# A change to a kernel

A Trainium2 kernel in Tile. Each change is traced through the code before it is run; then its result is given, and at the end why.

## The inputs

From the reference program:

~~~python
D_MODEL = 1024
BATCH = 1
SEQ = 1024
DEPTH = 1
CHUNK = 64
N_MEM = 256
EPS = 1e-6
SB_HEADS = 8
SB_HEAD_DIM = 64
SB_WIDTH = SB_HEADS * SB_HEAD_DIM
SB_Q_BLOCK = 128
GDN_HEADS = 4
GDN_HEAD_DIM = 128
GDN_WIDTH = GDN_HEADS * GDN_HEAD_DIM
CONV_WIDTH = 4
X_HEADS = 4
X_HEAD_DIM = D_MODEL // X_HEADS
PEER_HEADS = 8
PEER_KEYS = 128
PEER_EXPERTS = PEER_KEYS * PEER_KEYS
PEER_TOPK = 16
PEER_QDIM = 256
PEER_TOKEN_BLOCK = 128
IN_SPLIT_SIZES = (SB_WIDTH, SB_WIDTH, SB_WIDTH, GDN_WIDTH, GDN_WIDTH, GDN_WIDTH, GDN_WIDTH,
                  GDN_HEADS, GDN_HEADS, D_MODEL, D_MODEL)
IN_COLS = 3 * SB_WIDTH + 4 * GDN_WIDTH + 2 * GDN_HEADS + 2 * D_MODEL
kernel_name = "hybrid_stickbreak_gdn_peer_block"
_drawn_inputs = setup_inputs
def setup_inputs(seed: int = 0) -> dict:
    key = jax.random.key(seed)
    ks = jax.random.split(key, 24)
    f32 = jnp.float32
    def nrm(k, shape, scale):
        return jax.random.normal(k, shape, f32) * scale
    def gain(k, shape):
        return 1.0 + 0.02 * jax.random.normal(k, shape, f32)
    L, D = DEPTH, D_MODEL
    a_log = jnp.log(jax.random.uniform(ks[5], (L, GDN_HEADS), f32, 1.0, 16.0))
    dt = jnp.exp(jax.random.uniform(ks[6], (L, GDN_HEADS), f32, math.log(1e-3), math.log(1e-1)))
    dt_bias = dt + jnp.log(-jnp.expm1(-dt))
    return {
        "x": nrm(ks[0], (BATCH, SEQ, D), 1.0),
        "mem": nrm(ks[1], (BATCH, N_MEM, D), 1.0),
        "g_mix": gain(ks[2], (L, D)),
        "w_in": nrm(ks[3], (L, D, IN_COLS), D ** -0.5),
        "gdn_conv": nrm(ks[4], (L, CONV_WIDTH, 3 * GDN_WIDTH), CONV_WIDTH ** -0.5),
        "gdn_a_log": a_log,
        "gdn_dt_bias": dt_bias,
        "gdn_norm_g": gain(ks[7], (L, GDN_HEAD_DIM)),
        "w_sb_up": nrm(ks[8], (L, SB_WIDTH, D), SB_WIDTH ** -0.5),
        "w_gdn_up": nrm(ks[9], (L, GDN_WIDTH, D), GDN_WIDTH ** -0.5),
        "w_mix_out": nrm(ks[10], (L, D, D), D ** -0.5),
        "g_cross": gain(ks[11], (L, D)),
        "g_mem": gain(ks[12], (L, D)),
        "w_cq": nrm(ks[13], (L, D, D), D ** -0.5),
        "w_ckv": nrm(ks[14], (L, D, 2 * D), D ** -0.5),
        "w_co": nrm(ks[15], (L, D, D), D ** -0.5),
        "g_peer": gain(ks[16], (L, D)),
        "w_pq": nrm(ks[17], (L, D, PEER_HEADS * PEER_QDIM), D ** -0.5),
        "peer_subkeys": nrm(ks[18], (L, PEER_HEADS, 2, PEER_KEYS, PEER_QDIM // 2), (PEER_QDIM // 2) ** -0.5),
        "peer_u": nrm(ks[19], (L, PEER_EXPERTS, D), D ** -0.5),
        "peer_v": nrm(ks[20], (L, PEER_EXPERTS, D), PEER_HEADS ** -0.5),
        "g_final": gain(ks[21], (D,)),
    }
def setup_inputs(seed=0):
    import zlib
    import numpy as np
    out = dict(_drawn_inputs(seed))
    spreads = {}
    factors = {'gdn_norm_g': 3.811, 'g_cross': 7.562, 'g_mem': 6.01, 'g_final': 7.535, 'g_peer': 8.0}
    for name, (base, spread) in spreads.items():
        noise = np.random.default_rng([zlib.crc32(name.encode()), seed]).standard_normal(out[name].shape)
        drawn = base * np.exp(spread * noise) if base else spread * noise
        out[name] = __import__('jax').numpy.asarray(drawn.astype(out[name].dtype))
    for name, factor in factors.items():
        out[name] = (out[name] * factor).astype(out[name].dtype)
    return out
~~~

## The kernel

This version passes the check below. Parts that the changes do not touch are left out, as marked.

~~~python
# ... lines 1 to 4 stand in the diff
from concourse._compat import with_exitstack
F32 = mybir.dt.float32
F32R = mybir.dt.float32r
BF = mybir.dt.bfloat16
I32 = mybir.dt.int32
U32 = mybir.dt.uint32
U16 = mybir.dt.uint16
AF = mybir.ActivationFunctionType
OP = mybir.AluOpType
AX = mybir.AxisListType
PSUM = bass.MemoryType.PSUM
DRAM = bass.MemoryType.DRAM
P = 128
D = 1024
SEQ = 1024
NMEM = 256
GROUPS = ((0, 256), (256, 384), (640, 384))
NDENSE = 1
TMAX = max(n for _, n in GROUPS)
KD = D // P
# ... lines 25 to 32 stand in the diff
                 dt_bias, gdn_g, w_sb, w_gdn, w_mix, w_cq, w_ckv, w_co, w_pq, subk, peer_u, peer_v, peer_ut,
                 g_final, out):
    nc = tc.nc
    act, vec, pe, pool, sp = nc.scalar, nc.vector, nc.tensor, nc.gpsimd, nc.sync
    def open_pool(name, bufs=1, space=None, side=None, where=ctx):
        kw = {}
        if space is not None:
            kw["space"] = space
        if side is not None:
            kw["side"] = side
        return where.enter_context(tc.tile_pool(name=name, bufs=bufs, **kw))
    dram = open_pool("dram", space=DRAM)
    const = open_pool("const")
    wp = open_pool("wp", 2)
    gp = open_pool("gp", 1)
    pp = open_pool("pp", 2, PSUM)
    pz = open_pool("pz", 2, PSUM)
    pa = open_pool("pa", 2, PSUM)
    px = open_pool("px", 2, PSUM)
    def copy(o, i, scale=1.0):
        return act.activation(o, i, AF.Copy, scale=scale)
    def func(o, i, f, **kw):
        return act.activation(o, i, f, **kw)
    def stt(o, a, s, b, op0, op1):
        return vec.scalar_tensor_tensor(out=o, in0=a, scalar=s, in1=b, op0=op0, op1=op1)
    def split(hi, lo, src, scale=1.0):
        copy(hi, src, scale)
        if scale == 1.0:
            vec.tensor_sub(lo, src, hi)
        else:
            stt(lo, src, scale, hi, OP.mult, OP.subtract)
    def sigmoid(o, i):
        func(o, i, AF.Exp, scale=-1.0)
        func(o, o, AF.Ln, bias=1.0)
        func(o, o, AF.Exp, scale=-1.0)
    def rsqrt(o, i):
        func(o, i, AF.Ln, bias=epsc)
        func(o, o, AF.Exp, scale=-0.5)
    def acc_keep(o, lhsT, rhs, start):
        pe.matmul(o, lhsT=lhsT, rhs=rhs, start=start, stop=True, skip_group_check=True)
    def z_tile():
        return pz.tile([P, 512], F32, name="z")
    def a_tile():
        return pa.tile([P, 512], F32, name="acc")
    def j_tile():
# ... lines 78 to 83 stand in the diff
    gn = const.tile([P, 4, KD], F32, name="gn")
    sp.dma_start(gn, gains)
    sl = const.tile([4, 4, P], F32, name="sl")
    sp.dma_start(sl, sel)
    cv = const.tile([P, 12, 4], F32, name="cv")
    sp.dma_start(cv, conv)
    gg = const.tile([P, 1], F32, name="gg")
    sp.dma_start(gg, gdn_g)
    ab = const.tile([4, 2], F32, name="ab")
    sp.dma_start(ab[:, 0:1], a_log)
# ... lines 94 to 104 left out
    func(neg_a, ab[:, 0:1], AF.Exp)
    vec.tensor_scalar(neg_a, neg_a, -1.0, None, op0=OP.mult)
    idb = const.tile([P, P], BF, name="idb")
    vec.tensor_copy(idb, ident)
    mk = const.tile([P, 2, P], BF, name="mk")
    vec.tensor_copy(mk, cs[:, C_SB:C_SB + 2])
    trir = const.tile([P, 2, P], F32R, name="trir")
    vec.tensor_copy(trir, cs[:, C_TRI:C_TRI + 2])
    io16 = const.tile([P, 16], BF, name="io16")
    pool.iota(io16, pattern=[[1, 16]], base=0, channel_multiplier=0, allow_small_or_imprecise_dtypes=True)
    state = [const.tile([P, 4, P], F32, name=f"state{i}") for i in range(2)]
# ... lines 116 to 123 stand in the diff
    mv_sc = dram.tile([P, 2, D], F32, name="mv_sc")
    gate_sc = dram.tile([len(GROUPS), 20, P, TMAX], F32, name="gate_sc")
    xn_sc = dram.tile([SEQ, D], F32, name="xn_sc")
    xr_sc = dram.tile([SEQ, D], F32, name="xr_sc")
    id_sc = dram.tile([SEQ, NSLOT], I32, name="id_sc")
    it_sc = dram.tile([SEQ // P, NSLOT, P], I32, name="it_sc")
    gt_sc = dram.tile([SEQ, NSLOT], F32, name="gt_sc")
    g_sc = dram.tile([P, P, TMAX], F32, name="g_sc")
    def norm_t(hi, lo, tmp, xs, gi, n, keep=None):
        ps = a_tile()[:, :n]
        for k in range(KD):
            sq = tmp.tile([P, n], F32, name="sq")
            func(sq, xs(k), AF.Square)
            pe.matmul(ps, lhsT=cs[:, C_MEAN], rhs=sq, start=k == 0, stop=k == KD - 1)
        rs = tmp.tile([P, n], F32, name="rs", bufs=1)
        rsqrt(rs, ps)
        for k in range(KD):
            y = tmp.tile([P, n], F32, name="sq") if keep is None else keep[:, k]
            stt(y, xs(k), gn[:, gi, k:k + 1], rs, OP.mult, OP.mult)
# ... lines 143 to 149 left out
    def proj(w, col0, ncol, hi, lo, n, kt=KD):
        wv = w.rearrange("(k p) c -> p k c", p=P)
        for c in range(0, ncol, P):
            raw = wp.tile([P, KD, P], F32, name="raw", bufs=3)
# ... lines 154 to 159 left out
            yield c // P, ps
    def memory_kv():
        with ExitStack() as es:
            mp = open_pool("mp", 1, where=es)
            tmp = open_pool("mt", 2, where=es)
            mt = mp.tile([P, KD, NMEM], F32, name="mt")
            sp.dma_start(mt, mem_t.rearrange("(k p) m -> p k m", p=P))
            hi, lo = mp.tile([P, KD, NMEM], F32R, name="mhi"), mp.tile([P, KD, NMEM], F32R, name="mlo")
            norm_t(hi, lo, tmp, lambda k: mt[:, k], 2, NMEM)
            mv = mp.tile([P, 2, D], F32, name="mt")
            for i, ps in proj(w_ckv, 0, 2 * D, hi, lo, NMEM):
                e = tmp.tile([P, NMEM], F32, name="me")
                copy(e, ps)
                if i < KD:
                    sp.dma_start(mk_sc[:, i], e)
                else:
                    pt = z_tile()
                    for b in range(2):
                        pe.transpose(pt[:, b * P:(b + 1) * P], e[:, b * P:(b + 1) * P], ident)
                    vec.tensor_copy(mv[:, :, (i - KD) * P:(i - KD + 1) * P],
                                    pt[:, :2 * P].rearrange("p (b c) -> p b c", b=2))
            sp.dma_start(mv_sc, mv)
    xt_v = x_t.rearrange("(k p) t -> p k t", p=P)
    def stick(tmp, kT, vN, qT, sbo, e, qb, t0, on_act):
        r = slice(64 * e, 64 * e + 64)
        qs = slice(qb * P - t0, (qb + 1) * P - t0)
        car, oT_ = a_tile(), a_tile()
        for kb in range(qb, -1, -1):
            ks = slice(kb * P, (kb + 1) * P)
            z = z_tile()
            for h in range(4):
                acc_keep(z[:, h * P:(h + 1) * P], kT[r, h, ks], qT[r, h, qs], h == 0)
            if kb == qb:
                acc_keep(by4(z), idb, mk[:, 0, None, :].to_broadcast([P, 4, P]), False)
            l = tmp.tile([P, 512], F32, name="l")
            func(l, z, AF.Abs)
            func(l, l, AF.Exp, scale=-1.0)
            func(l, l, AF.Ln, bias=1.0)
            stt(l, z, 0.0, l, OP.max, OP.add)
# ... lines 199 to 201 left out
            for s in (sh, so):
                acc_keep(z, trir[:, 0], s, False)
            a = tmp.tile([P, 512], F32, name="a")
            if kb == qb:
                func(a, z, AF.Exp)
            else:
                (copy if on_act else vec.tensor_copy)(a, car)
                vec.tensor_add(a, z, a)
                func(a, a, AF.Exp)
            if kb:
                for s in (sh, so):
                    acc_keep(car, trir[:, 1], s, kb == qb and s is sh)
# ... lines 214 to 320 stand in the diff
        t1 = t0 + T
        last = t1 == SEQ
        with ExitStack() as eo:
            po = open_pool(f"po{g}", 1, where=eo)
            xh, xl = po.tile([P, KD, T], F32R, name="xhi"), po.tile([P, KD, T], F32R, name="xlo")
            sbo = po.tile([P, 4, T], F32, name="sbo")
            qkv = [po.tile([P, 4, T], F32, name=f"gc{i}") for i in range(3)]
            bT = po.tile([4, T], F32, name="bT")
            gT = po.tile([4, T], F32, name="gT")
            with ExitStack() as es:
                pn = open_pool(f"pn{g}", 1, where=es)
                tmp = open_pool(f"ta{g}", 2, where=es)
                for k in range(0, KD, 2):
                    sp.dma_start(qkv[k // 4][:, k % 4:k % 4 + 2], xt_v[:, k:k + 2, t0:t1])
                norm_t(xh, xl, tmp, lambda k: qkv[k // 4][:, k % 4], 0, T)
                kT = pn.tile([P, 4, t1], F32, name="kT")
                vN = pn.tile([P, t1 // P, 512], F32, name="vN")
                if g:
                    sp.dma_start(kT[:, :, :t0], k_sc[:, :, :t0])
                    sp.dma_start(vN[:, :t0 // P], v_sc[:, :t0 // P])
                qT = pn.tile([P, 4, T], F32, name="qT")
                for i, ps in proj(w_in, O_SB, 1536, xh, xl, T):
                    if i < 4:
                        copy(qT[:, i], ps, 0.125)
                    elif i < 8:
                        copy(kT[:, i - 4, t0:t1], ps)
                    else:
                        e = po.tile([P, T], F32, name="ev", bufs=2)
                        copy(e, ps)
# ... lines 350 to 357 stand in the diff
                for qb in range(t0 // P, t1 // P):
                    for e in range(2):
                        stick(tmp, kT, vN, qT, sbo, e, qb, t0, g > 0)
                for i, ps in proj(w_in, O_G, 1536, xh, xl, T):
                    c = po.tile([P, T + 3], F32, name="ev", bufs=2)
                    copy(c[:, 3:], ps)
# ... lines 364 to 370 stand in the diff
                vec.memset(raw, 0.0)
                wv = w_in.rearrange("(k p) c -> p k c", p=P)
                sp.dma_start(raw[:, :, 0:4], wv[:, :, O_B:O_B + 4])
                sp.dma_start(raw[:, :, 32:36], wv[:, :, O_A:O_A + 4])
                wh = wp.tile([P, KD, P], F32R, name="wh")
                wl = wp.tile([P, KD, P], F32R, name="wl")
                split(wh, wl, raw)
                ps = j_tile()[:, :T]
                mm3(ps, wh, wl, xh, xl, KD)
                sigmoid(bT, ps[0:4])
                ya = tmp.tile([4, T], F32, name="sq")
                yb = tmp.tile([4, T], F32, name="rs", bufs=1)
                func(ya, ps[32:36], AF.Identity, bias=ab[:, 1:2])
                func(yb, ya, AF.Abs)
                func(yb, yb, AF.Exp, scale=-1.0)
                func(yb, yb, AF.Ln, bias=1.0)
                stt(yb, ya, 0.0, yb, OP.max, OP.add)
# ... lines 388 to 394 stand in the diff
                    h = tmp.tile([P, T], F32, name="h")
                    sigmoid(h, d)
                    vec.tensor_mul(d, d, h)
                for i in range(8):
                    d = qkv[i // 4][:, i % 4]
                    h = tmp.tile([P, T], F32, name="h")
                    func(h, d, AF.Square)
                    ps = a_tile()[:, :T]
                    pe.matmul(ps, lhsT=cs[:, C_ONE], rhs=h, start=True, stop=True)
# ... lines 404 to 418 stand in the diff
                        e = po.tile([P, T], F32, name="ev", bufs=2)
                        sigmoid(e, ps)
                        if o == O_Z:
                            vec.tensor_mul(e, e, ps)
                        sp.dma_start(gate_sc[g, n, :, :T], e)
                        n += 1
                if g == 0:
                    memory_kv()
            x1 = open_pool(f"x1{g}", 1, side="right", where=x1_where).tile([P, KD, T], F32, name="x1")
            with ExitStack() as es:
                p1 = open_pool(f"e1{g}", 1, where=es)
                tmp = open_pool(f"e2{g}", 2, where=es)
                sbh = po.tile([P, 4, T], F32R, name="gc0")
                sbl = po.tile([P, 4, T], F32R, name="gc1")
                for i in range(4):
                    split(sbh[:, i], sbl[:, i], sbo[:, i])
                oh = po.tile([P, 4, T], F32R, name="gc2")
                ol = p1.tile([P, 4, T], F32R, name="ol")
                for h in range(4):
                    q = tmp.tile([P, T], F32, name="h")
                    func(q, oT[:, h], AF.Square)
                    ps = a_tile()[:, :T]
                    pe.matmul(ps, lhsT=cs[:, C_HMEAN], rhs=q, start=True, stop=True)
                    q = tmp.tile([P, T], F32, name="h")
                    rsqrt(q, ps)
                    stt(oT[:, h], oT[:, h], gg, q, OP.mult, OP.mult)
                    zr = tmp.tile([P, T], F32, name="zr")
                    sp.dma_start(zr, gate_sc[g, h, :, :T])
                    vec.tensor_mul(q, oT[:, h], zr)
# ... lines 448 to 451 left out
                for i in range(KD):
                    m = []
                    for b, it in enumerate((ws, wg)):
                        _, ps = next(it)
# ... lines 456 to 458 left out
                        m.append(gr)
                    vec.tensor_add(m[0], m[0], m[1])
                    split(mh[:, i], ml[:, i], m[0])
                for i, ps in proj(w_mix, 0, D, mh, ml, T):
                    xr = tmp.tile([P, T], F32, name="zr")
                    sp.dma_start(xr, xt_v[:, i, t0:t1])
                    vec.tensor_add(x1[:, i], ps, xr)
        return x1
    def cross(g, x1, T):
        NB = T // P
        with ExitStack() as es:
            p1 = open_pool(f"c1{g}", 1, where=es)
            tmp = open_pool(f"c2{g}", 2, where=es)
            mK = p1.tile([P, KD, NMEM], F32, name="mK")
            sp.dma_start(mK, mk_sc)
            mV = p1.tile([P, 2, D], F32, name="mV")
            sp.dma_start(mV, mv_sc)
            hi, lo = p1.tile([P, KD, T], F32R, name="xhi"), p1.tile([P, KD, T], F32R, name="xlo")
            norm_t(hi, lo, tmp, lambda k: x1[:, k], 1, T)
            qT = p1.tile([P, KD, T], F32, name="qT")
            for i, ps in proj(w_cq, 0, D, hi, lo, T):
                copy(qT[:, i], ps, 1.0 / 16)
            oh, ol = p1.tile([P, KD, T], F32R, name="xhi"), p1.tile([P, KD, T], F32R, name="xlo")
            for h in range(4):
                pT = tmp.tile([P, 2, T], F32, name="pT")
                for b in range(NB):
                    bs = slice(b * P, (b + 1) * P)
                    s = z_tile()[:, :NMEM]
# ... lines 487 to 489 left out
                    vec.tensor_reduce(mx[:, 0:1], s, op=OP.max, axis=AX.X)
                    vec.tensor_scalar(mx[:, 0:1], mx[:, 0:1], -1.0, None, op0=OP.mult)
                    p = tmp.tile([P, NMEM], F32, name="p")
                    func(p, s, AF.Exp, bias=mx[:, 0:1], accum_out=mx[:, 1:2])
                    vec.reciprocal(mx[:, 1:2], mx[:, 1:2])
                    vec.tensor_scalar(p, p, mx[:, 1:2], None, op0=OP.mult)
                    tp = a_tile().rearrange("p (m t) -> p m t", m=4)[:, :2]
                    for m in range(2):
                        pe.transpose(tp[:, m], p[:, m * P:(m + 1) * P], ident)
                    copy(pT[:, :, bs], tp)
                for d in range(2):
                    ps = j_tile()[:, :T]
                    for m in range(2):
                        pe.matmul(ps, lhsT=mV[:, m, (2 * h + d) * P:(2 * h + d + 1) * P], rhs=pT[:, m],
# ... lines 504 to 507 left out
    def routing(g, x1, t0, T, dense=None):
        NB = T // P
        with ExitStack() as es:
            p1 = open_pool(f"r1{g}", 1, where=es)
            tmp = open_pool(f"r2{g}", 2, where=es)
            sk = p1.tile([P, 16, P], F32, name="sk")
            sp.dma_start(sk, subk)
            if dense:
                xn = None
                hi, lo, acc, sel3 = dense
            else:
                xn = p1.tile([P, KD, T], F32, name="xn")
                hi, lo = p1.tile([P, KD, T], F32R, name="xhi"), p1.tile([P, KD, T], F32R, name="xlo")
            norm_t(hi, lo, tmp, lambda k: x1[:, k], 3, T, keep=xn)
            tv = p1.tile([P, NB, 16, 16], F32, name="tv")
            ti = p1.tile([P, NB, 16, 16], U32, name="ti")
            for i, ps in proj(w_pq, 0, 2048, hi, lo, T):
                q = tmp.tile([P, T], F32, name="q")
                copy(q, ps)
                s = a_tile()[:, :T].rearrange("p (b n) -> p b n", n=P)
                for b in range(NB):
                    pe.matmul(s[:, b], lhsT=q[:, b * P:(b + 1) * P], rhs=sk[:, i], start=True, stop=True)
                s0 = tmp.tile([P, NB, P], F32, name="s0")
                copy(s0, s)
                s1 = tmp.tile([P, NB, P], F32, name="s1")
                for b in range(NB):
                    vec.max(tv[:, b, i, 0:8], s0[:, b])
                for b in range(NB):
                    vec.match_replace(s1[:, b], tv[:, b, i, 0:8], s0[:, b], -3.0e38)
                for b in range(NB):
                    vec.max_index(ti[:, b, i, 0:8], tv[:, b, i, 0:8], s0[:, b])
                for b in range(NB):
                    vec.max(tv[:, b, i, 8:16], s1[:, b])
                for b in range(NB):
                    vec.max_index(ti[:, b, i, 8:16], tv[:, b, i, 8:16], s1[:, b])
            for b in range(NB):
                gt, ex = choose(tmp, tv[:, b], ti[:, b])
                if dense:
                    for w, src in enumerate((ex[:, 0], ex[:, 1], gt)):
                        tp = z_tile()
                        pe.transpose(tp[:, :P], src.rearrange("p h a -> p (h a)"), ident)
                        copy(sel3[:, w, b * P:(b + 1) * P], tp[:, :P])
                else:
                    store_choice(tmp, gt, ex, t0 // P + b)
            for src, dst in ((xn, xn_sc), (x1, xr_sc)):
                if src is None:
                    continue
                for b in range(NB):
                    e = acc[:, b] if dense else tmp.tile([P, D], F32, name="tr", bufs=1)
                    for hh in range(2):
                        tp = z_tile()
                        for k in range(4):
                            pe.transpose(tp[:, k * P:(k + 1) * P], src[:, 4 * hh + k, b * P:(b + 1) * P], ident)
                        copy(e[:, hh * 512:(hh + 1) * 512], tp)
                    if not dense:
                        sp.dma_start(dst[t0 + b * P:t0 + (b + 1) * P], e)
    def choose(tmp, tv, ti):
# ... lines 565 to 568 left out
        cd = tmp.tile([P, 8, 112], F32, name="cd", bufs=1)
        vec.tensor_add(cd[:, :, :64].rearrange("p h (a b) -> p h a b", b=16),
                       v0[:, :, 0:4, None].to_broadcast([P, 8, 4, 16]), v1[:, :, None, :].to_broadcast([P, 8, 4, 16]))
        vec.tensor_add(cd[:, :, 64:].rearrange("p h (a b) -> p h a b", b=4),
                       v0[:, :, 4:16, None].to_broadcast([P, 8, 12, 4]),
                       v1[:, :, None, 0:4].to_broadcast([P, 8, 12, 4]))
        ce = tmp.tile([P, 8, 112], F32, name="ce", bufs=1)
        bs = tmp.tile([P, 8, 16], F32, name="bs")
        bp = tmp.tile([P, 8, 16], U32, name="bp")
# ... lines 578 to 588 left out
        vec.tensor_sub(gt, bs, bs[:, :, 0:1].to_broadcast([P, 8, 16]))
        func(gt, gt, AF.Exp)
        sm = tmp.tile([P, 8], F32, name="sm")
        vec.tensor_reduce(sm, gt, op=OP.add, axis=AX.X)
        vec.reciprocal(sm, sm)
        vec.tensor_mul(gt, gt, sm[:, :, None].to_broadcast([P, 8, 16]))
# ... lines 595 to 598 left out
        vec.tensor_single_scalar(ra[:, 0], pi, 4, op=OP.arith_shift_right)
        vec.tensor_single_scalar(ra[:, 1], pi, 2, op=OP.arith_shift_right)
        vec.tensor_single_scalar(rb[:, 0], pi, 15, op=OP.bitwise_and)
        vec.tensor_single_scalar(rb[:, 1], pi, 3, op=OP.bitwise_and)
# ... lines 603 to 606 left out
        vec.tensor_scalar(fa[:, 1], fa[:, 1], -12.0, None, op0=OP.add)
        lm = tmp.tile([P, 8, 16], U16, name="lm")
        vec.tensor_single_scalar(lm, pi, 64, op=OP.is_ge)
        vec.copy_predicated(fa[:, 0], lm, fa[:, 1])
        vec.copy_predicated(fb[:, 0], lm, fb[:, 1])
        ex = tmp.tile([P, 2, 8, 16], F32, name="ex")
        for w, f in enumerate((fa, fb)):
            one = tmp.tile([P, 8, 16, 16], BF, name="one")
            vec.tensor_tensor(one, f[:, 0, :, :, None].to_broadcast([P, 8, 16, 16]),
                              io16[:, None, None, :].to_broadcast([P, 8, 16, 16]), op=OP.is_equal)
            vec.tensor_mul(one, one, pick(iff, w)[:, :, None, :].to_broadcast([P, 8, 16, 16]))
            vec.tensor_reduce(ex[:, w], one, op=OP.add, axis=AX.X)
        return gt, ex
    def store_choice(tmp, gt, ex, blk):
# ... lines 621 to 623 left out
        stt(ef.rearrange("p (h a) -> p h a", h=8), ex[:, 0], 128.0, ex[:, 1], OP.mult, OP.add)
# ... lines 625 to 627 left out
        tp = z_tile()
        pe.transpose(tp[:, :P], ef, ident)
        vec.tensor_copy(eid[:, 1], tp[:, :P])
        sp.dma_start(it_sc[blk], eid[:, 1])
    def fetch(src, index):
        t = gp.tile([P, D], F32, name="row", bufs=5)
# ... lines 634 to 636 left out
    def retrieve_u(blk, keep):
        rows = slice(blk * P, (blk + 1) * P)
        ix = gp.tile([P, NSLOT], I32, name="ix", bufs=2)
        sp.dma_start(ix, id_sc[rows])
        gt = gp.tile([P, NSLOT], F32, name="ggt", bufs=2)
# ... lines 642 to 644 left out
        hh = gp.tile([P, NSLOT], F32, name="hh", bufs=2)
        scr = gp.tile([P, D], BF, name="scr")
        for j in range(NSLOT):
            t = fetch(peer_u, ix[:, j:j + 1])
            vec.tensor_tensor_reduce(out=scr, in0=t, in1=xs, scale=1.0, scalar=0.0, op0=OP.mult, op1=OP.add,
                                     accum_out=hh[:, j:j + 1])
            yield
# ... lines 652 to 655 left out
        pe.transpose(tp[:, :P], hh, ident)
        ht = gp.tile([P, P], F32, name="ht", bufs=2)
        copy(ht, tp[:, :P])
        keep.append(ht)
    def retrieve_v(blk, keep):
        ht = keep[0]
        it = gp.tile([P, P], I32, name="it", bufs=2)
        sp.dma_start(it, it_sc[blk])
        for q in range(2):
            ac = px.tile([P, 512], F32, name="ac")
            for w in range(2):
                c0 = 64 * q + 32 * w
                sb = gp.tile([P, 32, 32], F32, name="sb")
                vec.tensor_mul(sb, ey, ht[:, c0:c0 + 32, None].to_broadcast([P, 32, 32]))
                for j in range(32):
                    t = fetch(peer_v, it[:, c0 + j:c0 + j + 1])
# ... lines 672 to 674 left out
                    yield
# ... lines 676 to 682 left out
    def finish(y, scr, ps, r0):
        fs = gp.tile([P, 2], F32, name="fs", bufs=2)
        func(scr, y, AF.Square, accum_out=fs[:, 0:1])
        pe.matmul(ps[:, 0:1], lhsT=cs[:, C_PAIR], rhs=fs[:, 0:1], start=True, stop=True)
        rsqrt(fs[:, 1:2], ps[:, 0:1])
        stt(y, y, fs[:, 1:2], gf, OP.mult, OP.mult)
        for d in range(2):
            sp.dma_start(out[r0:r0 + 64, 512 * d:512 * d + 512], y[64 * d:64 * d + 64])
    def spread_gates(g, sel3, T):
        with ExitStack() as es:
            tmp = open_pool(f"g{g}", 2, where=es)
            io = tmp.tile([P, P], F32, name="io", bufs=1)
            pool.iota(io, pattern=[[1, P]], base=0, channel_multiplier=0, allow_small_or_imprecise_dtypes=True)
            for c0 in range(0, T, 64):
                st = tmp.tile([P, P, 64], F32, name="st")
                for c in range(c0, c0 + 64, 4):
                    ps = by4(a_tile())
                    for j in range(4):
                        o0 = tmp.tile([P, P], F32, name="o0", bufs=4)
                        o1 = tmp.tile([P, P], F32, name="o1", bufs=4)
                        t = c + j
                        vec.tensor_scalar(o0, io, sel3[:, 0, t:t + 1], sel3[:, 2, t:t + 1], op0=OP.is_equal, op1=OP.mult)
                        vec.tensor_scalar(o1, io, sel3[:, 1, t:t + 1], None, op0=OP.is_equal)
                        pe.matmul(ps[:, j], lhsT=o1, rhs=o0, start=True, stop=True)
                    copy(st[:, :, c - c0:c - c0 + 4], ps.rearrange("p j r -> p r j"))
                for r in range(0, P, 32):
                    sp.dma_start(g_sc[r:r + 32, :, c0:c0 + 64].rearrange("r p t -> p r t"), st[:, r:r + 32])
    def retrieve_dense(g, xh, xl, acc, t0, T):
        NB = T // P
        RG = 4
        with ExitStack() as es:
            tmp = open_pool(f"h{g}", 2, where=es)
            ut_v = peer_ut.rearrange("(k p) e -> p k e", p=P)
            for r0 in range(0, P, RG):
                part = []
                for r in range(r0, r0 + RG):
                    raw = wp.tile([P, KD, P], F32, name="raw", bufs=3)
# ... lines 720 to 725 left out
                    vh = tmp.tile([P, D], F32R, name="vh", bufs=RG + 1)
                    vl = tmp.tile([P, D], F32R, name="vl", bufs=RG + 1)
# ... lines 728 to 735 left out
                    ah = tmp.tile([P, T], F32R, name="ah", bufs=RG + 1)
                    al = tmp.tile([P, T], F32R, name="al", bufs=RG + 1)
                    split(ah, al, h)
                    part.append((ah, al, vh, vl))
                for b in range(NB):
                    for d in range(2):
                        ps = z_tile()
# ... lines 743 to 746 left out
                                i += 1
                        vec.tensor_add(acc[:, b, dd], ps, acc[:, b, dd])
            gfull = gp.tile([P, D], F32, name="row", bufs=5)
            sp.dma_start(gfull, bass.AP(tensor=g_final.tensor, offset=g_final.offset, ap=[[0, P], [1, D]]))
            act.preload_act_table_set("natural_log_exp_and_others")
            for b in range(NB):
                fs = tmp.tile([P, 2], F32, name="fs")
                scr = gp.tile([P, D], F32, name="row", bufs=5)
                func(scr, acc[:, b], AF.Square, scale=D ** -0.5, accum_out=fs[:, 0:1])
                rsqrt(fs[:, 1:2], fs[:, 0:1])
# ... lines 757 to 768 stand in the diff
            keep = []
            its = [retrieve_u(blk, keep)]
            if pending:
                its.append(retrieve_v(*pending))
            run(*its)
            pending = (blk, keep)
        run(retrieve_v(*pending))
    for g, (t0, T) in enumerate(GROUPS):
        with ExitStack() as ed:
            with ExitStack() as ex:
                x1 = token_mixing(g, t0, T, ex)
                cross(g, x1, T)
                dense = None
                if g >= len(GROUPS) - NDENSE:
                    pd = open_pool(f"pd{g}", 1, where=ed)
                    dense = (pd.tile([P, KD, T], F32R, name="xh"), pd.tile([P, KD, T], F32R, name="xl"),
                             pd.tile([P, T // P, D], F32, name="acc"), pd.tile([P, 3, T], F32, name="sel3"))
                routing(g, x1, t0, T, dense)
            if dense:
                spread_gates(g, dense[3], T)
                retrieve_dense(g, *dense[:3], t0, T)
        if not dense:
            retrieve(t0, T)
def _constants(np):
    i = np.arange(P)
    r, c = i[:, None], i[None, :]
    m = np.zeros((NCST, P, P), np.float32)
    m[C_ID] = r == c
    m[C_SB] = np.where(r >= c, NEG, 0.0)
    m[C_DEC] = np.where(c >= r, 0.0, NEG)
    m[C_TRI] = np.where(r >= c, -1.0, 0.0)
    m[C_NONE] = -1.0
    m[C_MEAN] = 1.0 / D
    m[C_ONE] = 1.0
    m[C_HMEAN] = 1.0 / P
    m[C_CUM] = r <= c
# ... lines 805 to 812 stand in the diff
    return np.ascontiguousarray(m.transpose(1, 0, 2)), sel, np.eye(32, dtype=np.float32).reshape(1, 32 * 32)
def _arrays(inputs):
    import numpy as np
    a = {n: np.asarray(v) for n, v in inputs.items()}
    cst, sel, eye = _constants(np)
    fold = lambda v: v.reshape(KD, P).T
    lay = dict(
        x_t=a["x"][0].T, mem_t=a["mem"][0].T,
        gains=np.stack([fold(a[n][0]) for n in ("g_mix", "g_cross", "g_mem", "g_peer")], axis=1),
        cst=cst, sel=sel, eye=eye, w_in=a["w_in"][0],
# ... lines 823 to 830 left out
def kernel(**inputs):
    import concourse.bacc as _bacc
    import concourse.tile as _tile
    from concourse.bass_utils import run_bass_kernel_spmd as _run
# ... lines 835 to 844 left out
~~~

## The check

Each version is built for the chip and then run in the instruction-level simulator with its race detector on. The run must end, and the outputs must be finite and agree with the reference within bounds. A version can fail by a data race, a semaphore race, a deadlock, NaN or inf, wrong values, a read of memory that it has not written, or a refusal by the build. The simulator fills memory that was never written with NaN and refuses most reads of bytes that still belong to an earlier tile. Tile gives a tile its slot at its first write; tiles of one tag take their slots in the order in which the code first writes them, while other ready work may be reordered; a deadlock over slots is found when the kernel is built.

## Change 1, to the kernel above

~~~diff
--- before.py
+++ after.py
@@ -1,4 +1,5 @@
 from contextlib import ExitStack
+from itertools import chain as _chain
 import concourse.bass as bass
 import concourse.tile as tile
 from concourse import mybir
@@ -25,8 +26,8 @@
 EPS = 1e-6
 NSLOT = 128
 NEG = -1e30
-C_ID, C_SB, C_DEC, C_TRI, C_NONE, C_MEAN, C_ONE, C_HMEAN, C_CUM, C_PAIR, C_L0T, C_LV = range(12)
-NCST = C_LV + 7
+C_ID, C_SB, C_DEC, C_TRI, C_NONE, C_MEAN, C_ONE, C_HMEAN, C_CUM, C_PAIR, C_LT = range(11)
+NCST = C_LT + 7
 O_SB, O_G, O_Z, O_B, O_A, O_GS, O_GG = 0, 1536, 3072, 3584, 3588, 3592, 4616
 @with_exitstack
 def block_kernel(ctx: ExitStack, tc: tile.TileContext, x_t, mem_t, gains, cst, sel, eye, w_in, conv, a_log,
@@ -78,6 +79,12 @@
         return pp.tile([P, 512], F32, name="pj")
     def by4(t):
         return t.rearrange("p (h t) -> p h t", h=4)
+    def run(*its):
+        its = list(its)
+        while its:
+            for it in list(its):
+                if next(it, run) is run:
+                    its.remove(it)
     cs = const.tile([P, NCST, P], F32, name="cs")
     sp.dma_start(cs, cst)
     ident = cs[:, C_ID]
@@ -116,8 +123,6 @@
     vec.memset(state[0], 0.0)
     tail = const.tile([P, 12, 3], F32, name="tail")
     vec.memset(tail, 0.0)
-    lvm = [cs[:, C_LV + l].bitcast(U32)[:, None, :].to_broadcast([P, 4, P]) for l in range(7)]
-    l0t = cs[:, C_L0T].bitcast(U32)[:, None, :].to_broadcast([P, 4, P])
     k_sc = dram.tile([P, 4, SEQ], F32, name="k_sc")
     v_sc = dram.tile([P, SEQ // P, 512], F32, name="v_sc")
     mk_sc = dram.tile([P, KD, NMEM], F32, name="mk_sc")
@@ -214,107 +219,139 @@
             for h in range(4):
                 acc_keep(oT_[r, h * P:(h + 1) * P], vN[:, kb, h * P + 64 * e:h * P + 64 * e + 64],
                          a[:, h * P:(h + 1) * P], kb == qb and h == 0)
-        vec.tensor_copy(sbo[r, :, qs], by4(oT_[r]))
-    def delta(tmp, J, qc, kc, vc, bT, gT, S, S2, o):
-        def t4(name, bufs=1):
-            return tmp.tile([P, 4, P], F32, name=name, bufs=bufs)
-        ps = by4(z_tile())
-        pe.matmul(ps[:, 0, 0:4], lhsT=bT, rhs=ident[:4, :4], start=True, stop=True)
-        pe.matmul(ps[:, 0, 4:8], lhsT=gT, rhs=ident[:4, :4], start=True, stop=True)
-        bg = tmp.tile([P, 8], F32, name="bg")
-        vec.tensor_copy(bg, ps[:, 0, 0:8])
-        ps = by4(z_tile())
-        pe.matmul(ps[:, 0, 0:4], lhsT=cs[:, C_CUM], rhs=bg[:, 4:8], start=True, stop=True)
-        pe.matmul(ps[:4, 1], lhsT=bg[:, 4:8], rhs=cs[:, C_CUM], start=True, stop=True)
-        ngc = tmp.tile([P, 4], F32, name="ngc")
-        vec.tensor_scalar(ngc, ps[:, 0, 0:4], -1.0, None, op0=OP.mult)
-        gcr = tmp.tile([4, P], F32, name="gcr")
-        vec.tensor_copy(gcr, ps[:4, 1])
-        row = by4(a_tile())
-        for h in range(4):
-            acc_keep(row[:, h], sl[:, h], gcr, h == 0)
-        eg = t4("eg")
-        func(eg, row, AF.Exp)
-        sc = tmp.tile([P, 3, 4], F32, name="sc")
-        vec.tensor_add(sc[:, 1], row[:, :, P - 1], ngc)
-        func(sc[:, 1], sc[:, 1], AF.Exp)
-        func(sc[:, 0], ngc, AF.Exp, scale=-1.0)
-        vec.tensor_mul(sc[:, 0], sc[:, 0], bg[:, 0:4])
-        acc_keep(row, idb, mk[:, 1, None, :].to_broadcast([P, 4, P]), False)
-        dT = t4("dT")
-        for h in range(4):
-            func(dT[:, h], row[:, h], AF.Exp, bias=ngc[:, h:h + 1])
-        qd = t4("qd")
-        vec.tensor_mul(qd, qc, eg)
-        ps = by4(z_tile())
-        for h in range(4):
-            pe.matmul(ps[:, h], lhsT=sl[:, h], rhs=bT, start=True, stop=True)
-        kb = t4("kb")
-        vec.tensor_mul(kb, kc, ps)
-        pA, pQ = by4(a_tile()), by4(z_tile())
-        for h in range(4):
-            pe.matmul(pA[:, h], lhsT=kc[:, h], rhs=kb[:, h], start=True, stop=True)
-        AT = t4("AT", 2)
-        stt(AT, pA, -1.0, dT, OP.mult, OP.mult)
-        for h in range(4):
-            pe.matmul(pQ[:, h], lhsT=kc[:, h], rhs=qc[:, h], start=True, stop=True)
-        QT = t4("QT", 2)
-        vec.tensor_mul(QT, pQ, dT)
-        vec.copy_predicated(J[0], l0t, AT)
-        ps = by4(z_tile())
-        for h in range(4):
-            pe.transpose(ps[:, h], J[0][:, h], ident)
-        X = t4("X", 2)
-        copy(X, ps)
-        XT = J[0]
-        for l in range(1, 7):
-            ps = by4(z_tile())
-            for h in range(4):
-                pe.matmul(ps[:, h], lhsT=AT[:, h], rhs=X[:, h], start=True, stop=True)
-            vec.copy_predicated(J[l], lvm[l], ps)
-            pT = by4(a_tile())
-            for h in range(4):
-                pe.matmul(pT[:, h], lhsT=J[l][:, h], rhs=XT[:, h], start=True, stop=True)
-            if l < 6:
-                ps = by4(z_tile())
+        copy(sbo[r, :, qs], by4(oT_[r]))
+    class Chunk:
+        def __init__(self, tmp, par, qc, kc, vc, bT, gT):
+            self.tmp, self.par = tmp, par
+            self.qc, self.kc, self.vc, self.bT, self.gT = qc, kc, vc, bT, gT
+        def t4(self, name, own=False, bufs=1):
+            return self.tmp.tile([P, 4, P], F32, name=f"{name}{self.par}" if own else name, bufs=bufs)
+        def ps(self):
+            return by4(a_tile() if self.par else z_tile())
+        def prepare(self):
+            tmp, bT, gT, kc, qc = self.tmp, self.bT, self.gT, self.kc, self.qc
+            ps = self.ps()
+            pe.matmul(ps[:, 0, 0:4], lhsT=bT, rhs=ident[:4, :4], start=True, stop=True)
+            pe.matmul(ps[:, 0, 4:8], lhsT=gT, rhs=ident[:4, :4], start=True, stop=True)
+            self.bg = bg = tmp.tile([P, 8], F32, name=f"bg{self.par}")
+            vec.tensor_copy(bg, ps[:, 0, 0:8])
+            ps = self.ps()
+            pe.matmul(ps[:, 0, 0:4], lhsT=cs[:, C_CUM], rhs=bg[:, 4:8], start=True, stop=True)
+            pe.matmul(ps[:4, 1], lhsT=bg[:, 4:8], rhs=cs[:, C_CUM], start=True, stop=True)
+            ngc = tmp.tile([P, 4], F32, name="ngc")
+            vec.tensor_scalar(ngc, ps[:, 0, 0:4], -1.0, None, op0=OP.mult)
+            gcr = tmp.tile([4, P], F32, name="gcr")
+            vec.tensor_copy(gcr, ps[:4, 1])
+            yield
+            row = self.ps()
+            for h in range(4):
+                acc_keep(row[:, h], sl[:, h], gcr, h == 0)
+            eg = self.t4("eg")
+            func(eg, row, AF.Exp)
+            self.sc = sc = tmp.tile([P, 3, 4], F32, name=f"sc{self.par}")
+            vec.tensor_add(sc[:, 1], row[:, :, P - 1], ngc)
+            func(sc[:, 1], sc[:, 1], AF.Exp)
+            func(sc[:, 0], ngc, AF.Exp, scale=-1.0)
+            vec.tensor_mul(sc[:, 0], sc[:, 0], bg[:, 0:4])
+            vec.tensor_copy(sc[:, 2], eg[:, :, P - 1])
+            acc_keep(row, idb, mk[:, 1, None, :].to_broadcast([P, 4, P]), False)
+            dT = self.t4("dT")
+            for h in range(4):
+                func(dT[:, h], row[:, h], AF.Exp, bias=ngc[:, h:h + 1])
+            self.qd = self.t4("qd", True)
+            vec.tensor_mul(self.qd, qc, eg)
+            yield
+            ps = self.ps()
+            for h in range(4):
+                pe.matmul(ps[:, h], lhsT=sl[:, h], rhs=bT, start=True, stop=True)
+            kb = self.t4("kb")
+            vec.tensor_mul(kb, kc, ps)
+            pA = self.ps()
+            for h in range(4):
+                pe.matmul(pA[:, h], lhsT=kc[:, h], rhs=kb[:, h], start=True, stop=True)
+            self.AT = self.t4("AT", True)
+            stt(self.AT, pA, -1.0, dT, OP.mult, OP.mult)
+            pQ = self.ps()
+            for h in range(4):
+                pe.matmul(pQ[:, h], lhsT=kc[:, h], rhs=qc[:, h], start=True, stop=True)
+            self.QT = self.t4("QT", True)
+            vec.tensor_mul(self.QT, pQ, dT)
+            yield
+        def level(self, l):
+            b = self.t4("B", True, 2)
+            pool.tensor_tensor(b, self.AT, (cs[:, C_LT + l, None, :]).to_broadcast([P, 4, P]), op=OP.mult)
+            return b
+        def inverse(self):
+            yield from self.prepare()
+            XT = self.t4("XT", True)
+            vec.tensor_add(XT, self.level(0), ident[:, None, :].to_broadcast([P, 4, P]))
+            nb = self.level(1)
+            ps = self.ps()
+            for h in range(4):
+                pe.transpose(ps[:, h], XT[:, h], ident)
+            X = self.t4("X", True)
+            copy(X, ps)
+            for l in range(1, 7):
+                ps = self.ps()
+                acc_keep(ps, idb, idb[:, None, :].to_broadcast([P, 4, P]), True)
                 for h in range(4):
-                    pe.matmul(ps[:, h], lhsT=XT[:, h], rhs=J[l][:, h], start=True, stop=True)
-                X = t4("X", 2)
-                copy(X, ps)
-            XT = t4("XT", 2)
-            vec.tensor_copy(XT, pT)
-        ps = by4(z_tile())
-        for h in range(4):
-            pe.transpose(ps[:, h], vc[:, h], ident)
-        vb = t4("vb")
-        vec.tensor_mul(vb, ps, bg[:, 0:4, None].to_broadcast([P, 4, P]))
-        ps = by4(a_tile())
-        for h in range(4):
-            pe.transpose(ps[:, h], kc[:, h], ident)
-        kbd, kd = t4("kb"), t4("kd")
-        vec.tensor_mul(kbd, ps, sc[:, 0, :, None].to_broadcast([P, 4, P]))
-        vec.tensor_mul(kd, ps, sc[:, 1, :, None].to_broadcast([P, 4, P]))
-        ps = by4(z_tile())
-        for h in range(4):
-            pe.matmul(ps[:, h], lhsT=kbd[:, h], rhs=XT[:, h], start=True, stop=True)
-        nw = t4("dT")
-        copy(nw, ps, -1.0)
-        ps = by4(a_tile())
-        for h in range(4):
-            pe.matmul(ps[:, h], lhsT=XT[:, h], rhs=vb[:, h], start=True, stop=False)
-            pe.matmul(ps[:, h], lhsT=nw[:, h], rhs=S[:, h], start=False, stop=True)
-        vn = t4("vn")
-        copy(vn, ps)
-        ps = by4(z_tile())
-        for h in range(4):
-            pe.matmul(ps[:, h], lhsT=kd[:, h], rhs=vn[:, h], start=True, stop=True)
-        for h in range(4):
-            stt(S2[:, h], S[:, h], eg[:, h, P - 1:P], ps[:, h], OP.mult, OP.add)
-        ps = by4(a_tile())
-        for h in range(4):
-            pe.matmul(ps[:, h], lhsT=S[:, h], rhs=qd[:, h], start=True, stop=False)
-            pe.matmul(ps[:, h], lhsT=vn[:, h], rhs=QT[:, h], start=False, stop=True)
-        copy(o, ps)
+                    acc_keep(ps[:, h], nb[:, h], X[:, h], False)
+                if l < 6:
+                    nb = self.level(l + 1)
+                J = self.t4("J", True)
+                copy(J, ps)
+                yield
+                pT = self.ps()
+                for h in range(4):
+                    pe.matmul(pT[:, h], lhsT=J[:, h], rhs=XT[:, h], start=True, stop=True)
+                if l < 6:
+                    ps = self.ps()
+                    for h in range(4):
+                        pe.matmul(ps[:, h], lhsT=XT[:, h], rhs=J[:, h], start=True, stop=True)
+                    X = self.t4("X", True)
+                    copy(X, ps)
+                XT = self.t4("XT", True)
+                (copy if l % 2 else vec.tensor_copy)(XT, pT)
+                yield
+            self.XT = XT
+        def scan(self, S, S2, o):
+            XT, sc, bg = self.XT, self.sc, self.bg
+            ps = self.ps()
+            for h in range(4):
+                pe.transpose(ps[:, h], self.vc[:, h], ident)
+            vb = self.t4("vb")
+            vec.tensor_mul(vb, ps, bg[:, 0:4, None].to_broadcast([P, 4, P]))
+            ps = self.ps()
+            for h in range(4):
+                pe.transpose(ps[:, h], self.kc[:, h], ident)
+            kbd, kd = self.t4("kb"), self.t4("kd")
+            vec.tensor_mul(kbd, ps, sc[:, 0, :, None].to_broadcast([P, 4, P]))
+            vec.tensor_mul(kd, ps, sc[:, 1, :, None].to_broadcast([P, 4, P]))
+            yield
+            ps = self.ps()
+            for h in range(4):
+                pe.matmul(ps[:, h], lhsT=kbd[:, h], rhs=XT[:, h], start=True, stop=True)
+            nw = self.t4("dT")
+            copy(nw, ps, -1.0)
+            yield
+            ps = self.ps()
+            for h in range(4):
+                pe.matmul(ps[:, h], lhsT=XT[:, h], rhs=vb[:, h], start=True, stop=False)
+                pe.matmul(ps[:, h], lhsT=nw[:, h], rhs=S[:, h], start=False, stop=True)
+            vn = self.t4("eg")
+            copy(vn, ps)
+            yield
+            ps = self.ps()
+            for h in range(4):
+                pe.matmul(ps[:, h], lhsT=kd[:, h], rhs=vn[:, h], start=True, stop=True)
+            for h in range(4):
+                stt(S2[:, h], S[:, h], sc[:, 2, h:h + 1], ps[:, h], OP.mult, OP.add)
+            ps = self.ps()
+            for h in range(4):
+                pe.matmul(ps[:, h], lhsT=S[:, h], rhs=self.qd[:, h], start=True, stop=False)
+                pe.matmul(ps[:, h], lhsT=vn[:, h], rhs=self.QT[:, h], start=False, stop=True)
+            copy(o, ps)
+            yield
     chunk_no = [0]
     def token_mixing(g, t0, T, x1_where):
         NB = T // P
@@ -350,8 +387,8 @@
                         pt = z_tile()
                         for b in range(NB):
                             pe.transpose(pt[:, b * P:(b + 1) * P], e[:, b * P:(b + 1) * P], ident)
-                        vec.tensor_copy(vN[:, t0 // P:t1 // P, (i - 8) * P:(i - 7) * P],
-                                        pt[:, :T].rearrange("p (b c) -> p b c", c=P))
+                        copy(vN[:, t0 // P:t1 // P, (i - 8) * P:(i - 7) * P],
+                             pt[:, :T].rearrange("p (b c) -> p b c", c=P))
                 if not last:
                     sp.dma_start(k_sc[:, :, t0:t1], kT[:, :, t0:t1])
                     sp.dma_start(v_sc[:, t0 // P:t1 // P], vN[:, t0 // P:t1 // P])
@@ -364,7 +401,7 @@
                     vec.tensor_copy(c[:, :3], tail[:, i])
                     vec.tensor_copy(tail[:, i], c[:, T:])
                     d = qkv[i // 4][:, i % 4]
-                    vec.tensor_scalar(d, c[:, 0:T], cv[:, i, 0:1], None, op0=OP.mult)
+                    copy(d, c[:, 0:T], cv[:, i, 0:1])
                     for j in range(1, 4):
                         stt(d, c[:, j:j + T], cv[:, i, j:j + 1], d, OP.mult, OP.add)
                 raw = wp.tile([P, KD, P], F32, name="raw", bufs=3)
@@ -388,7 +425,6 @@
                 vec.tensor_scalar(gT, yb, neg_a, None, op0=OP.mult)
             oT = open_pool(f"pq{g}", 1, where=eo).tile([P, 4, T], F32, name="oT")
             with ExitStack() as es:
-                p1 = open_pool(f"d1{g}", 1, where=es)
                 tmp = open_pool(f"d2{g}", 2, where=es)
                 for i in range(12):
                     d = qkv[i // 4][:, i % 4]
@@ -404,15 +440,21 @@
                     h = tmp.tile([P, T], F32, name="h")
                     rsqrt(h, ps)
                     stt(d, d, P ** -0.5 if i < 4 else 1.0, h, OP.mult, OP.mult)
-                J = [p1.tile([P, 4, P], F32, name=f"J{l}") for l in range(7)]
-                for l in range(7):
-                    pool.tensor_copy(J[l], ident[:, None, :].to_broadcast([P, 4, P]))
+                chunks, scans = [], []
                 for c in range(NB):
                     cc = slice(c * P, (c + 1) * P)
+                    ch = Chunk(tmp, c % 2, qkv[0][:, :, cc], qkv[1][:, :, cc], qkv[2][:, :, cc], bT[:, cc], gT[:, cc])
                     cur = chunk_no[0] % 2
                     chunk_no[0] += 1
-                    delta(tmp, J, qkv[0][:, :, cc], qkv[1][:, :, cc], qkv[2][:, :, cc], bT[:, cc], gT[:, cc],
-                          state[cur], state[1 - cur], oT[:, :, cc])
+                    chunks.append(ch)
+                    scans.append((state[cur], state[1 - cur], oT[:, :, cc]))
+                for c in range(0, NB, 2):
+                    its = [ch.inverse() for ch in chunks[c:c + 2]]
+                    if c:
+                        its.append(_chain.from_iterable(chunks[i].scan(*scans[i]) for i in (c - 2, c - 1)))
+                    run(*its)
+                for i in range((NB - 1) // 2 * 2, NB):
+                    run(chunks[i].scan(*scans[i]))
                 n = 0
                 for o, m in ((O_Z, 512), (O_GS, 2048)):
                     for i, ps in proj(w_in, o, m, xh, xl, T):
@@ -757,12 +799,6 @@
                 o = gp.tile([P, D], F32, name="row", bufs=5)
                 stt(o, acc[:, b], fs[:, 1:2], gfull, OP.mult, OP.mult)
                 sp.dma_start(out[t0 + b * P:t0 + (b + 1) * P], o)
-    def run(*its):
-        its = list(its)
-        while its:
-            for it in list(its):
-                if next(it, run) is run:
-                    its.remove(it)
     def retrieve(t0, T):
         pending = None
         for blk in range(t0 // P, (t0 + T) // P):
@@ -805,8 +841,7 @@
     m[C_PAIR] = np.where(r % 64 == c % 64, 1.0 / D, 0.0)
     for l in range(7):
         b = 1 << l
-        m[C_LV + l] = ((r // b) % 2 == 1) & (c // b == r // b - 1)
-    m[C_L0T] = m[C_LV].T
+        m[C_LT + l] = ((c // b) % 2 == 1) & (r // b == c // b - 1)
     sel = np.zeros((4, 4, P), np.float32)
     for h in range(4):
         sel[h, h] = 1.0
~~~

### Trace

1. Hunks in order.
- Import of `chain`; `C_L0T`, `C_LV` replaced by `C_LT` (`NCST` 17); `run` moved up; `lvm`, `l0t` removed.
- `stick`: the last evacuation becomes a ScalarE `copy`.
- `delta` becomes `Chunk` with generators `prepare`, `inverse`, `scan`. Per-parity tags in pool `d2` (`bg`, `sc`, `qd`, `AT`, `QT`, `B` with 2 bufs, `XT`, `X`, `J`). Shared tags `ngc`, `gcr` (pool default, 2 bufs) and `eg`, `dT`, `kb`, `vb`, `kd` (1 buf). PSUM is `z` for parity 0 and `acc` for parity 1, 2 bufs each.
- `vN` evacuation and the first conv tap move to ScalarE.
- Pool `d1` and the `J` list are removed; chunks run in pairs, interleaved by `run`.
- Constants: `m[C_LT + l]` is the transpose of the old `C_LV + l`.

2. Schedule by hand. `GROUPS` gives NB = 2, 3, 3. For g=0: `run(inv0, inv1)`, then `range(0, 2)` scans 0 and 1 one after the other. For g=1: c=0 runs `inv0, inv1`; c=2 runs `inv2` beside `chain(scan0, scan1)`; then `range(2, 3)` runs scan 2. Every chunk is inverted and scanned once, with scans in state order.

3. g=0, shared tags under round-robin. Segment 1: ch0 then ch1 write `ngc`, `gcr`; two tiles in two slots, both read in segment 2. Segment 2 of ch0 writes `eg`#0; `func`, `tensor_copy(sc[:, 2], eg...)` and `tensor_mul(self.qd, qc, eg)` finish with it inside the segment, so ch1's `eg` can take the slot.

4. `dT`, one slot. The order of writes is ch0 segment 2 (`dT`#0), then ch1 segment 2 (`dT`#1). The readers of `dT`#0 are in ch0 segment 3: `stt(self.AT, pA, -1.0, dT, ...)` and `tensor_mul(self.QT, pQ, dT)`. These are traced after the write of `dT`#1. Does that close a cycle? `dT`#1 gets its slot when `dT`#0 is released. ch0's segment 3 needs `z` tiles, `kb`#0 (the first `kb`), `AT0`, `QT0`, and nothing from ch1. Other ready work may be reordered, so ch0's segment 3 runs first, then `dT`#1 is written. ch1 meanwhile holds one `acc` slot (`row`), which ch0 does not need. `kb`#1 follows `kb`#0, and both are read within their segments. There is no cycle in g=0.

5. Inverse loop, one slot per tag. `XT` new is written from `pT` after the old `XT` is read by the `pT` and `ps` matmuls. The two PSUM tiles `pT` and `ps` fill both slots of the parity's tag; the earlier `ps` was freed by `copy(J, ps)`. `X` new waits for the reads of old `X` in the J step, which come earlier. `B`: level(0) and level(1) fill two slots; level(0) is freed by `tensor_add(XT, ...)`, so level(2) has room while level(1) is read. These all resolve.

6. g=1, c=2. Chunk 2 has `par = 2 % 2 = 0`, the same tags as chunk 0, whose scan is still pending. Rounds are traced as inv2 then chain:
- R1: inv2 segment 1 writes `z` tiles a, b and `bg0` new; scan0 segment 1 reads old `bg0` in `vb`.
- R2: inv2 segment 2 writes `row` (`z`), `eg`, `sc0` new, `dT`, `qd0` new; scan0 segment 2 writes `nw = self.t4("dT")`.
- R3: inv2 segment 3; scan0 segment 3 writes `vn = self.t4("eg")`.
- R4: scan0 segment 4 reads old `qd0`, `QT0`, `sc0`.

7. First check, `bg0`. It is `tmp.tile([P, 8], ..., name=f"bg{self.par}")` with no `bufs`, so the pool's 2 applies. The new and old tiles coexist, and the same holds for `sc0`. This one closes.

8. `qd0`: `self.qd = self.t4("qd", True)` passes `bufs=1`. Chunk 2's `vec.tensor_mul(self.qd, qc, eg)` needs the slot that chunk 0's `qd` holds until `pe.matmul(ps[:, h], lhsT=S[:, h], rhs=self.qd[:, h], ...)` in scan0 segment 4. In that loop the matmuls are `start=True, stop=False` for h, then `lhsT=vn[:, h]`, into one PSUM tile.

9. What do those readers wait for? Their tile is the last `ps = self.ps()` of scan0, a `z` tile. The `z` tiles in trace order are: inv2 a, b; scan0 vc-transpose, kc-transpose; inv2 `row`; scan0 `nw` psum; inv2 segment 3 (three tiles: bT, `pA`, `pQ`); scan0 `vn` psum; inv2 transposes and the J psum; scan0 `kd` psum; scan0 output psum. Tiles of one tag are first written in code order, so the output psum comes after the `kd` psum, whose first write is `matmul(lhsT=kd[:, h], rhs=vn[:, h])`. That needs `vn`.

10. `vn` is tag `eg`, one slot, written after chunk 2's `eg` in code order. It gets the slot only when chunk 2's `eg` is released. One reader of that `eg` is `vec.tensor_mul(self.qd, qc, eg)`, the write of the new `qd0`.

11. The cycle is: new `qd0` write waits for release of old `qd0`; that waits for the scan0 output matmuls; these wait for `vn` (directly through the `kd` psum order); `vn` waits for release of chunk 2's `eg`; that waits for the new `qd0` write. No reordering of ready work breaks it, since each link is a slot or data dependency or the order of first writes within a tag.

12. A second cycle confirms it. `nw` (tag `dT`) follows chunk 2's `dT`, whose last reader is `tensor_mul(self.QT, pQ, dT)`. That writes new `QT0` (1 buf), whose old tile is read in scan0 segment 4 with `lhsT=vn`, and `vn` is computed from `nw`. This closes on itself too.

13. Could a refusal or another fault come sooner?
- `pool.tensor_tensor(b, self.AT, cs[...])` has only SBUF operands, which GpSimd may use.
- `acc_keep(ps, idb, idb broadcast, True)` has the bf16 form of the `mk` call in `stick` and writes 512 columns, one bank. The fp32 matmuls after it add with `start=False` onto bits it set.
- `copy(d, c[:, 0:T], cv[:, i, 0:1])` passes a `[P, 1]` pointer as `scale`. The Trainium skill, "ScalarE: Activation LUTs", allows per-partition scale operands. Whether the builder accepts one for Copy is not visible in the printed lines.
- `copy(sbo[r], oT_[r])` uses the same partition range for input and output.
- Space: `d1` (7 × 2 KiB) and the doubled `AT`, `QT`, `X`, `XT`, `vn` go. The new set is 19 tiles of 2 KiB against 22 before, so it shrinks.

14. Arithmetic. `nb = AT * maskT` as `lhsT` gives (A ∘ mask) @ X. X is block diagonal at size b, so masking before the product equals masking after it, and the identity matmul supplies the diagonal that `J[l]` held. `sc[:, 2]` carries `eg[:, :, P - 1]`, written before its read in `scan`. The values would agree.

15. Weighing. The slot cycles of steps 11 and 12 arise in g=1 on every schedule, and a deadlock over slots is found when the kernel is built, before any simulation. A builder refusal of the pointer scale on Copy is possible but unsupported by the printed lines, and ranks below. The forecast is a deadlock.

Verdict before the run: it deadlocks (chance of passing: 3 in 100).

### Result

The version deadlocked.

~~~text
DeadlockException: Deadlock detected!
Tile gc0_12044 (needed by I-12046, InstActivation from kernel.py::54) is waiting for a slot of tag 'gc0' (without tag= or offset=, a tile's tag is its name) of pool 'po1' (bufs=1); all of that tag's slots are held by gc0_8785.
Tile vb_11097 (needed by I-11098, InstTensorTensor from kernel.py::323) is waiting for a slot of tag 'vb' (without tag= or offset=, a tile's tag is its name) of pool 'd21' (bufs=1); all of that tag's slots are held by vb_10965.
Tile qd0_10995 (needed by I-10996, InstTensorTensor from kernel.py::262) is waiting for a slot of tag 'qd0' (without tag= or offset=, a tile's tag is its name) of pool 'd21' (bufs=1); all of that tag's slots are held by qd0_10587.
Tile dT_11002 (needed by I-11003, InstActivation from kernel.py::54) is waiting for a slot of tag 'dT' (without tag= or offset=, a tile's tag is its name) of pool 'd21' (bufs=1); all of that tag's slots are held by dT_10990.
Tile kd_11105 (needed by I-11107, InstTensorTensor from kernel.py::329) is waiting for a slot of tag 'kd' (without tag= or offset=, a tile's tag is its name) of pool 'd21' (bufs=1); all of that tag's slots are held by kd_10973.
Tile z_11025 (needed by I-11026, InstMatmult from kernel.py::339) is waiting for a slot of tag 'z' (without tag= or offset=, a tile's tag is its name) of pool 'pz' (bufs=2); all of that tag's slots are held by z_10997, z_11018.
Tile acc_11118 (needed by I-11119, InstMatmult from kernel.py::333) is waiting for a slot of tag 'acc' (without tag= or offset=, a tile's tag is its name) of pool 'pa' (bufs=2); all of that tag's slots are held by acc_11092, acc_11099.
Tile QT0_11023 (needed by I-11024, InstTensorTensor from kernel.py::278) is waiting for a slot of tag 'QT0' (without tag= or offset=, a tile's tag is its name) of pool 'd21' (bufs=1); all of that tag's slots are held by QT0_10629.
[cut]
~~~

## Trying a fix

Steps 8, 11 and 12 found it: `qd0_10995` waits on `qd0_10587`, `QT0_11023` on `QT0_10629`, and `nw` (`dT_11002`) on chunk 2's `dT_10990`. Parity 0 needs second `qd` and `QT` slots; `nw` needs a tag idle then, and `J` costs no space.

~~~diff
--- before.py
+++ after.py
@@ -259,5 +259,5 @@
             for h in range(4):
                 func(dT[:, h], row[:, h], AF.Exp, bias=ngc[:, h:h + 1])
-            self.qd = self.t4("qd", True)
+            self.qd = self.t4("qd", True, 2 - self.par)
             vec.tensor_mul(self.qd, qc, eg)
             yield
@@ -275,5 +275,5 @@
             for h in range(4):
                 pe.matmul(pQ[:, h], lhsT=kc[:, h], rhs=qc[:, h], start=True, stop=True)
-            self.QT = self.t4("QT", True)
+            self.QT = self.t4("QT", True, 2 - self.par)
             vec.tensor_mul(self.QT, pQ, dT)
             yield
@@ -332,5 +332,5 @@
             for h in range(4):
                 pe.matmul(ps[:, h], lhsT=kbd[:, h], rhs=XT[:, h], start=True, stop=True)
-            nw = self.t4("dT")
+            nw = self.t4("J", True)
             copy(nw, ps, -1.0)
             yield
~~~

In round 2 `qd0` no longer waits on `scan0`, nor `nw` on chunk 2's `dT`; `vn` follows a freed `eg`. `nw` is read in round 3, before chunk 2's first `J0` in round 4, as is the old `XT0`. With NB at most 3, parity 1 never overlaps its successor. Recounted, the large tiles go from 21 to 23, adding 4 KiB; space looks sufficient. The `dT` exchange between the first pair already passed. A numerical or race fault hidden by the build is the remaining risk. Chance of passing: 84 in 100.

The patched version was refused by the build.

~~~text
ValueError: Not enough space for pool "mt" with 5 kb per partition, max_allocated=0 in MemoryType.SB. There was 4.40625 kb per partition left
  Pool allocated at kernel.py:44
  line 877, in kernel: block_kernel(tc, **args)
~~~

### A second try, on top of the first

The first patch fell short on space, before the deadlock could be retested. In g=0, `memory_kv` opens pool `mt` while `d2` is still open. Its `sq` and `me` take two 1 KiB slots each and `rs` one, 5 KiB in all; 4.40625 were left. The large `d2` tiles are 2 KiB: `qd` 3, `AT` 2, `QT` 3, `B` 4, `XT` 2, `X` 2, `J` 2, plus `eg`, `dT`, `kb`, `vb`, `kd`, so 23. The deadlocked version had 21, and the kernel before it 22 across `d1` and `d2`. A repair must free at least 0.59375 KiB. `vb` can use its parity's `X` slot: the inverse is finished with it, and `scan0` reads `vb` in round 3, before chunk 2's first `X0` in round 4. `AT0` is rewritten in round 3, before that read in code order.

~~~diff
--- before.py
+++ after.py
@@ -320,5 +320,5 @@
             for h in range(4):
                 pe.transpose(ps[:, h], self.vc[:, h], ident)
-            vb = self.t4("vb")
+            vb = self.t4("X", True)
             vec.tensor_mul(vb, ps, bg[:, 0:4, None].to_broadcast([P, 4, P]))
             ps = self.ps()
~~~

Dropping tag `vb` returns 2 KiB, leaving 6.40625 for the 5 that `mt` needs. The 22 large tiles equal the passing kernel's count, and `cs` is one 512-byte matrix smaller, so the later groups should fit as well. The new reuse adds no cycle: each `X` write follows all reads of the preceding holder in code order. The second `qd0` and `QT0` slots stay. What remains is a numerical or race fault that the build has hidden. Chance of passing: 88 in 100.

The patched version passed the check.

The pass bears out both parts: the slot cycle is gone and 22 large tiles fit. The patch cures the fault and keeps chunk 2's inverse beside scan 0; it was not run on a chip. The `J` and `X` reuse gives up a little freedom: chunk 2's first `X0` waits for `vb`'s last read. An NB of 4 would need second parity-1 slots too, and not for `qd` and `QT` alone. No run tested a hunk alone.

## Why change 1 failed

The rule that decides comes from the check and the build's message: tiles of one tag get slots in written order, and a slot is freed after its tile's last reader. The earlier `delta` ran one chunk at a time, so no scan was pending when the next chunk's tiles were written.

Space was a fault of the first patch, not of change 1: pools open together must fit in one partition, so group 0, which needs no second `qd0` or `QT0` slot, still pays for them while `memory_kv` opens its pools.

On a chip. The build stops while the instructions are being ordered, so no program exists and nothing reaches a chip.

The trace in hindsight. Steps 8, 10, 11 and 12 decided it. Step 13 is false in "19 tiles of 2 KiB against 22": the old set is 7 `J`, 7 single tags and 8 doubled, 22; the new is 5 shared, 12 per-parity (`qd`, `AT`, `QT`, `XT`, `X` and `J`, twice each) and 4 `B`, 21. It still shrinks, by one tile, and that margin mattered: two more tiles did not fit beside `mt`. Step 13 is also false in "the doubled `AT`, `QT`, `X`, `XT`, `vn` go": `vn` had one slot, and the other four still take two slots each, one per parity. Step 13's doubt about a pointer `scale` on Copy is settled: the patched version keeps that line and passed.

To carry over. When generators are interleaved over shared tags, list for each overlapping pair of stages the tags they share. Check that no new tile waits for a slot whose last reader itself waits, through data, slots or the order of first writes within a tag, or any other fixed order, for that new tile to be written. A last reader that is merely traced later is harmless, as with `dT` in the first pair. Before adding slots, count the space of every pool open at the same time, and look first for a tag that is idle in those rounds.
